# A change to a kernel

A Trainium2 kernel in Tile. Each change is traced through the code before it is run; then its result is given, and at the end why.

## The inputs

From the reference program:

~~~python
D_MODEL = 1024
BATCH = 1
SEQ = 2048
DEPTH = 2
DEC_BATCH = 1
DEC_SEQ = 512
PAST_LEN = 128
N_EVEN = (DEPTH + 1) // 2
N_ODD = DEPTH // 2
A_HEAD_DIM = 128
A_W = D_MODEL // 2
A_HEADS = A_W // A_HEAD_DIM
B_KEY_DIM = 64
B_VAL_DIM = 128
B_HEADS = (D_MODEL // 2) // B_VAL_DIM
B_K_W = B_HEADS * B_KEY_DIM
B_V_W = B_HEADS * B_VAL_DIM
GK_RANK = 16
GLA_GATE_NORM = 16.0
C_HEAD_DIM = 64
C_W = D_MODEL // 2
C_HEADS = C_W // C_HEAD_DIM
C_KV_HEADS = C_HEADS // 4
C_GROUP = C_HEADS // C_KV_HEADS
C_KV_W = C_KV_HEADS * C_HEAD_DIM
WINDOW = 128
ATT_BLOCK = 128
ROPE_THETA = 10000.0
D_HEAD_DIM = 64
D_W = D_MODEL // 2
D_HEADS = D_W // D_HEAD_DIM
W_RANK = 32
A_RANK = 32
RWKV_LN_EPS = 64e-5
CHUNK = 64
ALPHA = (2 * DEPTH) ** 0.25
BETA = (8 * DEPTH) ** -0.25
EV_SIZES = (A_W, A_W, A_W, A_W, A_W, B_K_W, B_K_W, B_V_W, GK_RANK, GK_RANK, B_V_W)
EV_IN = sum(EV_SIZES)
D_SIZES = (D_W, D_W, D_W, W_RANK, W_RANK, A_RANK, D_W)
D_SLAB = sum(D_SIZES)
OD_IN = sum(OD_SIZES)
~~~

The reference program's inputs, by name, type and shape:

~~~text
x_prompt: float32 [1, 2048, 1024]
x_sample: float32 [1, 512, 1024]
c_prompt: float32 [1, 1024]
c_sample: float32 [1, 1024]
ev_w_mod: float32 [1, 1024, 3072]
ev_b_mod: float32 [1, 3072]
ev_w_in: float32 [1, 1024, 4128]
hgrn_lb_logits: float32 [2, 2, 512]
hgrn_norm: float32 [1, 512]
gla_w_gk: float32 [1, 2, 16, 256]
gla_b_gk: float32 [1, 2, 256]
gla_norm: float32 [1, 512]
ev_w_out: float32 [1, 1024, 1024]
ev_ln_g: float32 [1, 1024]
ev_ln_b: float32 [1, 1024]
od_w_mod: float32 [1, 1024, 3072]
od_b_mod: float32 [1, 3072]
od_w_in: float32 [1, 1024, 3424]
swa_sink: float32 [1, 8]
rwkv_mix: float32 [1, 2, 2144]
rwkv_w0: float32 [1, 2, 512]
rwkv_w_w2: float32 [1, 2, 32, 512]
rwkv_a0: float32 [1, 512]
rwkv_a_w2: float32 [1, 32, 512]
rwkv_k_k: float32 [1, 512]
rwkv_k_a: float32 [1, 512]
rwkv_r_k: float32 [1, 512]
rwkv_ln_w: float32 [1, 512]
rwkv_ln_b: float32 [1, 512]
od_w_out: float32 [1, 1024, 1024]
od_ln_g: float32 [1, 1024]
od_ln_b: float32 [1, 1024]
~~~

## The kernel

This version passes the check below. Parts that the changes do not touch are left out, as marked.

~~~python
import math
from contextlib import ExitStack
import numpy as np
import concourse.bass as bass
import concourse.tile as tile
from concourse import mybir
from concourse._compat import with_exitstack
F32 = mybir.dt.float32
F32R = mybir.dt.float32r
I32 = mybir.dt.int32
BF16 = mybir.dt.bfloat16
AF = mybir.ActivationFunctionType
ALU = mybir.AluOpType
PSUM = bass.MemoryType.PSUM
DRAM = bass.MemoryType.DRAM
D = 1024
KT = 8
NB = 512
CH = 128
# ... lines 20 to 32 left out
class Common:
    def __init__(self, ctx, tc, a, seqs):
        self.ctx, self.tc, self.nc, self.a = ctx, tc, tc.nc, a
        self.seqs = seqs
        self.T = sum(n for _, n in seqs)
        self.nblk = self.T // NB
# ... lines 39 to 42 left out
        self.const = ctx.enter_context(tc.tile_pool(name="const", bufs=1))
        self.dram = ctx.enter_context(tc.tile_pool(name="dram", bufs=1, space=DRAM))
        self.lanes = {}
# ... lines 46 to 48 left out
        self.ident = self.load_const("ident", [128, 128])
        self.ones = self.const.tile([128, 128], F32, name="onesm")
        nc.vector.memset(self.ones, 1.0 / 128.0)
    def add(self, lane, gen):
        self.lanes.setdefault(lane, []).append(gen)
    def tick(self, n=1):
        for _ in range(n):
            for q in list(self.lanes.values()):
                while q:
                    try:
                        next(q[0])
                        break
                    except StopIteration:
                        q.pop(0)
    def drain(self, lane=None):
        while any(self.lanes.get(lane, []) if lane else [x for q in self.lanes.values() for x in q]):
# ... lines 65 to 68 left out
    def pool(self, ctx, name, bufs=1, side=None):
        return ctx.enter_context(self.tc.tile_pool(name=name, bufs=bufs, side=side, reuse_waits="tile"))
# ... lines 71 to 74 left out
    def load_const(self, name, shape, src=None):
# ... lines 76 to 82 left out
    def tt(self, out, a, b, op, eng=None):
        (eng or self.nc.vector).tensor_tensor(out=out, in0=a, in1=b, op=op)
    def stt(self, out, a, s, b, op0, op1, eng=None):
        (eng or self.nc.vector).scalar_tensor_tensor(out=out, in0=a, scalar=s, in1=b, op0=op0, op1=op1)
    def ts(self, out, a, s1, s2, op0, op1=None, eng=None):
        eng = eng or self.nc.vector
# ... lines 89 to 92 left out
    def mm(self, out, lhsT, rhs, start=True, stop=True):
        self.nc.tensor.matmul(out=out, lhsT=lhsT, rhs=rhs, start=start, stop=stop)
# ... lines 95 to 97 left out
    def w_tile(self, dram_w, c0, n):
        nc = self.nc
        st = self.wst.tile([128, KT, 128], F32, tag="wst", name="wst")
        nc.sync.dma_start(out=st[:, :, 0:n], in_=dram_w[:, c0:c0 + n].rearrange("(k p) c -> p k c", p=128))
        hi = self.wp.tile([128, KT, 128], F32R, tag="whi", name="whi")
        lo = self.wp.tile([128, KT, 128], F32R, tag="wlo", name="wlo")
        self.act(hi[:, :, 0:n], st[:, :, 0:n], AF.Copy)
        self.tt(lo[:, :, 0:n], st[:, :, 0:n], hi[:, :, 0:n], ALU.subtract, nc.gpsimd)
        return hi, lo, n
    def proj(self, w, h, ticks=1):
        hi, lo, n = w
        hh, hl = h
        ps = self.pp.tile([128, NB], F32, tag="pp", name="pp")
        for k in range(KT):
            if k in (0, 3, 6):
                self.tick(ticks)
            self.mm(ps[0:n], hi[:, k, 0:n], hh[:, k], start=(k == 0), stop=False)
            self.mm(ps[0:n], hi[:, k, 0:n], hl[:, k], start=False, stop=False)
            self.mm(ps[0:n], lo[:, k, 0:n], hh[:, k], start=False, stop=(k == KT - 1))
        return ps
    def mod_init(self):
        nc, a = self.nc, self.a
        S = len(self.seqs)
        c = self.const.tile([128, KT, S], F32, name="cT")
        nc.sync.dma_start(out=c, in_=a["cT"])
        self.cs = self.const.tile([128, KT, S], F32, name="cS")
# ... lines 124 to 127 left out
    def mod_tiles(self, l, w, t0, nt):
        S = len(self.seqs)
        ps = self.pt.tile([128, nt, S], F32, tag="t", name="mps")
# ... lines 131 to 160 left out
    def gate_rows(self, l, pool):
        out = []
        ones = self.const.tile([128, 128], F32, name=f"allones{l}")
# ... lines 164 to 176 left out
    def out_proj(self, l, o_scr, x_src, emit_tile):
        tc, nc, a = self.tc, self.nc, self.a
        with ExitStack() as ctx:
# ... lines 180 to 197 left out
            for b in range(self.nblk):
# ... lines 199 to 203 left out
                for t in range(4):
# ... lines 205 to 210 left out
                    for hf in range(2):
                        cs = slice(hf * NB, hf * NB + NB)
# ... lines 213 to 241 left out
class Even(Common):
# ... lines 243 to 328 left out
        return self.wk.tile([128, n], dt, tag=tag, bufs=bufs, name=tag)
# ... lines 330 to 346 left out
    def silu_from(self, ps, out, tag="sg"):
# ... lines 348 to 350 left out
    def att(self, kf, qf, kb, qb):
        nc = self.nc
        at = self.wk.tile([128, 4, 128], F32, tag="at", bufs=1, name="at")
        bA, bB = self.abuf
        H = 64
        pa = self.pt.tile([128, 4, 128], F32, tag="t", name="pa")
        pb = self.pt.tile([128, 4, 64], F32, tag="t", name="pb")
        for c in range(4):
# ... lines 359 to 361 left out
            A, B, W = slice(o, o + H), slice(o + H, o + CH), slice(o, o + CH)
# ... lines 363 to 378 left out
        ps = self.psum()
# ... lines 380 to 384 left out
    def post(self, o, col, b):
# ... lines 386 to 391 left out
        ps = self.psum()
        self.mm(ps, self.ones, sq)
        rs = self.wt("sq2")
        self.act(rs, ps, AF.Ln, bias=self.eps6)
# ... lines 396 to 410 left out
    def hgrn(self, h):
        nc, a = self.nc, self.a
        W = [self.w_tile(a["w0"], h * 640 + 128 * j, 128) for j in range(5)]
        nch = self.T // CH
        cols = [self.sm.tile([128, nch, 2], F32, tag=f"cl{d}", name=f"cl{d}") for d in range(2)]
        every = slice(0, 128)
        for s, (o0, n) in enumerate(self.seqs):
            live, state = {}, {"z": None, "done": False}
            b0, b1 = o0 // NB, (o0 + n) // NB
            for b in range(b0, b1):
# ... lines 421 to 423 left out
                E, K, Q = {}, {}, {}
# ... lines 425 to 446 left out
                for d in range(2):
                    Q[d] = self.wt("q0", bufs=2) if d == 0 else qb
                    self.stt(Q[d], q, self.nol[:, d, h:h + 1], E[d], ALU.mult, ALU.mult)
                ps = self.proj(W[4], hb)
# ... lines 451 to 453 left out
                self.add("P", self.hgrn_block(h, b, c0, K, Q, vT, oT, dSb, cols, state, b == b1 - 1))
            self.add("B", self.hgrn_back(h, b0, b1, live, cols, state))
    def hgrn_block(self, h, b, c0, K, Q, vT, oT, dSb, cols, state, last):
# ... lines 457 to 463 left out
        at = yield from self.att(K[0], Q[0], K[1], Q[1])
        for d in range(2):
            p = self.psum()
            for c in range(4):
                sl = slice(c * CH, c * CH + CH)
                self.mm(p[:, sl], kt[d][:, sl], vtok[:, sl])
            if d == 0:
                dsf = self.wt("dsf")
                nc.scalar.copy(dsf, p)
            else:
                nc.scalar.copy(dSb, p)
            yield
        po = self.po.tile([128, NB], F32, tag="o", name="po")
        for c in range(4):
            sl = slice(c * CH, c * CH + CH)
# ... lines 479 to 481 left out
            if z is not None:
# ... lines 483 to 488 left out
            self.mm(po[:, sl], vtok[:, sl], at[:, c], start=True, stop=z is None)
            if z is not None:
                self.mm(po[:, sl], st, Q[0][:, sl], start=False, stop=True)
            state["z"] = zn
            yield
        nc.scalar.copy(oT, po)
# ... lines 495 to 497 left out
    def hgrn_back(self, h, b0, b1, live, cols, state):
        nc = self.nc
        while not state["done"]:
            yield
        z = None
        for b in reversed(range(b0, b1)):
            oT, qb, dSb = live[b]
            po = self.po.tile([128, NB], F32, tag="o", name="po")
            lastb = z is None
            for c in reversed(range(4)):
                cc = b * 4 + c
                sl = slice(c * CH, c * CH + CH)
                em, eg = cols[1][:, cc, 0:1], cols[1][:, cc, 1:2]
                zn = self.wk.tile([128, 128], F32, tag="zb", bufs=2, name="zb")
                if z is not None:
# ... lines 513 to 517 left out
                    self.mm(po[:, sl], st, qb[:, sl])
# ... lines 519 to 521 left out
            w = slice(0, 3 * CH) if lastb else slice(0, NB)
            ob = oT[:, w]
            self.tt(ob, po[:, w], ob, ALU.add)
            yield from self.post(oT, h, b)
    def gla(self, h):
        nc, a = self.nc, self.a
        base = 4 * 640 + h * 384
        if h == 0:
            WL = self.w_tile(a["w0"], 4 * 640 + 4 * 384, 32)
        W = [self.w_tile(a["w0"], base + 128 * j, 128) for j in range(3)]
        nch = self.T // CH
        cols = self.sm.tile([128, nch, 2], F32, tag="cl0", name="cl0")
        HF = (slice(0, 64), slice(64, 128))
        for s, (o0, n) in enumerate(self.seqs):
            live, state = {}, {"done": False}
            b0, b1 = o0 // NB, (o0 + n) // NB
            for b in range(b0, b1):
# ... lines 539 to 542 left out
                if h == 0:
                    ps = self.proj(WL, hb)
                    self.act(zl[0:32], ps[0:32], AF.Copy)
                    self.tt(zl[32:64], ps[0:32], zl[0:32], ALU.subtract)
                    nc.scalar.copy(zl[64:96], zl[0:32])
# ... lines 548 to 550 left out
                ps = self.proj(W[1], hb)
                vT = self.wt("vT", bufs=2)
                nc.scalar.copy(vT, ps)
                pz = self.psum()
                self.mm(pz, self.gw[:, h * 128:h * 128 + 128], zl)
# ... lines 556 to 571 left out
                ps = self.proj(W[2], hb)
# ... lines 573 to 575 left out
                ps = self.proj(W[0], hb)
# ... lines 577 to 582 left out
    def gla_block(self, h, k, q, vT, oT, dS, state, last):
# ... lines 584 to 588 left out
        at = yield from self.att(k[0:64], q[0:64], k[64:128], q[64:128])
        p = self.psum()
        for c in range(4):
            sl = slice(c * CH, c * CH + CH)
            self.mm(p[:, sl], kt[:, sl], vtok[:, sl])
        nc.scalar.copy(dS, p)
        yield
        po = self.po.tile([128, NB], F32, tag="o", name="po")
        for c in range(4):
            sl = slice(c * CH, c * CH + CH)
            self.mm(po[:, sl], vtok[:, sl], at[:, c])
        nc.scalar.copy(oT, po)
# ... lines 601 to 603 left out
    def gla_back(self, h, b0, b1, live, cols, state):
        nc = self.nc
        HF = (slice(0, 64), slice(64, 128))
        while not state["done"]:
            yield
        z = [None, None]
        for i in range(4 * (b1 - b0)):
            for d in range(2):
# ... lines 612 to 616 left out
                if z[d] is None:
# ... lines 618 to 626 left out
        for b in range(b0, b1):
            oT, qd, dS = live[b]
            po = self.po.tile([128, NB], F32, tag="o", name="po")
            for c in range(4):
                sl = slice(c * CH, c * CH + CH)
                self.mm(po[:, sl], dS[:, sl], qd[:, sl])
            self.tt(oT, po, oT, ALU.add)
            yield from self.post(oT, 4 + h, b)
def odd_cols():
# ... lines 636 to 641 left out
    base = 1280
    sw = list(range(64, 128)) + list(range(0, 64))
    for p in range(4):
        for off, perm in ((0, None), (512, None), (1024, sw), (1632, sw)):
            o = base + off + 128 * p
            out += [o + j for j in (perm or range(128))]
    out += list(range(base + 1536, base + 1632))
# ... lines 649 to 654 stand in the diff
        nc = self.nc
        self.x1_scr = self.dram.tile([self.T, 1024], F32, name="x1_scr")
        self.h1_scr = self.dram.tile([self.nblk, 2, 128, KT, NB], F32, name="h1_scr")
        def emit(b, t, y, pools):
            wk, sm = pools
# ... lines 660 to 680 left out
            ts = slice(t * 128, t * 128 + 128)
# ... lines 682 to 685 left out
    def get_h1(self, b):
        hh = self.hp.tile([128, KT, NB], F32R, tag="hh", name="hh")
        hl = self.hp.tile([128, KT, NB], F32R, tag="hl", name="hl")
        self.nc.sync.dma_start(out=hh[:].bitcast(F32), in_=self.h1_scr[b, 0])
        self.nc.sync.dma_start(out=hl[:].bitcast(F32), in_=self.h1_scr[b, 1])
        return hh, hl
    def rwkv_consts(self):
# ... lines 693 to 704 left out
        nb = self.nblk
        self.z_scr = self.dram.tile([4, 2, nb, 128, 8, 256], F32, name="z_scr")
        self.v_scr = self.dram.tile([4, 2, nb, 64, 8, 128], F32, name="v_scr")
        self.g_scr = self.dram.tile([4, nb, 128, NB], F32, name="g_scr")
        self.bv_scr = self.dram.tile([4, nb, 128, NB], F32, name="bv_scr")
        self.l_scr = self.dram.tile([nb, 3, 96, NB], F32, name="l_scr")
        self.aq_scr = self.dram.tile([2, nb, 128, 4, NB], F32, name="aq_scr")
        self.ak_scr = self.dram.tile([2, 128, 2, self.T], F32, name="ak_scr")
        self.av_scr = self.dram.tile([2, 128, self.T // 128, 64], F32, name="av_scr")
        self.ag_scr = self.dram.tile([2, nb, 128, 2, NB], F32, name="ag_scr")
        self.ecol = self.const.tile([128, 4, 2, self.T // RC], F32, name="ecol")
# ... lines 716 to 720 left out
    def layer1_proj(self):
        tc, nc, a = self.tc, self.nc, self.a
        T = self.T
        with ExitStack() as ctx:
            mkp = lambda n, b: ctx.enter_context(tc.tile_pool(name=n, bufs=b, space=PSUM, reuse_waits="tile"))
# ... lines 726 to 729 left out
            zp = self.pool(ctx, "zp", 3)
            self.wk = self.pool(ctx, "wk1")
            cp = self.pool(ctx, "cp1")
            lw = cp.tile([96, 3, 512], F32R, name="lw_s")
# ... lines 734 to 741 left out
            rst = cp.tile([128, 8, 65], BF16, name="rst65")
            nc.vector.memset(rst, 1.0)
            nc.vector.memset(rst[:, :, 0:1], 0.0)
            self.rst65 = rst
            self.sfb = []
            for d in range(2):
                t = cp.tile([128, 8, 65], F32, name=f"sf{d}")
# ... lines 749 to 759 stand in the diff
                        h = self.get_h1(b)
# ... lines 761 to 769 stand in the diff
                                nc.gpsimd.memset(t[0:m, 0:1], 0.0)
                            else:
# ... lines 772 to 796 stand in the diff
        T0 = b * NB
        t0 = T0 - self.seqs[self.blk_seq[b]][0]
        if j >= 3:
            sg = self.tmp()
# ... lines 801 to 803 left out
            yield
            return
        m = 64 if j == 2 else 128
        sw = self.tmp()
# ... lines 808 to 816 stand in the diff
            for c in range(4):
                self.tr(vp[:, c * 128:(c + 1) * 128], x[:, c * 128:(c + 1) * 128])
            vt = self.tmp()
            v4 = vt[:, 0:256].rearrange("p (c j) -> p c j", j=64)
            nc.scalar.copy(v4, vp.rearrange("p (c j) -> p c j", j=128)[:, :, 64:128])
# ... lines 822 to 825 left out
        self.tt(xc[0:m], x[0:m], cos[0:m], ALU.mult)
        self.tt(sw[0:m], sw[0:m], sin[0:m], ALU.mult)
# ... lines 828 to 834 left out
        for i, t in enumerate((hi, lo)):
# ... lines 836 to 852 left out
        return self.wk.tile([128, n], dt, tag=tag, bufs=bufs, name=tag)
    def tmp(self):
        return self.wk.tile([128, NB], F32, tag="tmp", bufs=TMP1, name="tmp")
    def rwkv_rows(self, p, b, z):
# ... lines 857 to 859 left out
        H0, H1 = slice(0, 64), slice(64, 128)
        if p == 0:
# ... lines 862 to 870 left out
            for j in range(3):
                r = slice(32 * j, 32 * j + 32)
# ... lines 873 to 883 left out
        ps = self.psum()
        self.mm(ps, self.bones, sq)
# ... lines 886 to 891 left out
        for j in range(3):
# ... lines 893 to 895 left out
            self.mm(ps, self.lw[:, j, p * 128:p * 128 + 128], t)
# ... lines 897 to 914 left out
        nc.scalar.copy(X2[H0], km[H0])
        nc.scalar.copy(X1[H1], km[H1])
# ... lines 917 to 921 left out
        ps = self.psum()
        self.mm(ps, self.swones, t)
# ... lines 924 to 929 left out
        for d in range(2):
# ... lines 931 to 940 left out
            if d == 1:
                vv = self.tmp()
                nc.scalar.copy(vv, v[:, ::-1])
# ... lines 944 to 956 left out
            nc.scalar.copy(vt, vp)
# ... lines 958 to 961 left out
        self.rows_out -= 1
    def layer1_core(self):
        tc, nc, a = self.tc, self.nc, self.a
        with ExitStack() as ctx:
            cp = self.pool(ctx, "cp2")
            lp = self.pool(ctx, "lp2")
            self.wk = self.pool(ctx, "wk2", bufs=2)
            self.ap = self.pool(ctx, "ap2", bufs=2)
            mkp = lambda n, b: ctx.enter_context(tc.tile_pool(name=n, bufs=b, space=PSUM, reuse_waits="tile"))
            pg, pr, pT, pc = mkp("pg", 1), mkp("pr", 1), mkp("pT", 2), mkp("pc", 1)
            self.pa, po2 = mkp("pa", 2), mkp("po2", 1)
            self.po = po2.tile([128, 2, 2, 128], F32, name="pso")
            pcb = pc.tile([128, 2, 4, 64], F32, name="chain")
            self.pt = pr
            mk = cp.tile([128, 2, 64], F32, name="mk")
# ... lines 977 to 1000 stand in the diff
                    for i in range(n // NB):
                        steps.append((p, o0 // NB + i, i == 0))
            N = len(steps)
            data = {}
# ... lines 1005 to 1018 stand in the diff
                            yield
                        cs = slice(4 * hf, 4 * hf + 4)
                        sw = SW[d][u % NS]
                        GB = [lp.tile([128, 4, 128], F32, tag=f"GB{d}{hd}", bufs=4, name="GB") for hd in range(2)]
                        R = lp.tile([128, 4, 128], F32, tag=f"R{d}", bufs=4, name="R")
                        rho = lp.tile([128, 4, 64], F32, tag=f"rho{d}", bufs=4, name="rho")
                        data[n, d, hf] = (GB, R, rho, sw)
                        Z = lp.tile([128, 4, 256], F32, tag="Z", bufs=2, name="Zc")
                        nc.sync.dma_start(out=Z, in_=self.z_scr[p, d, b, :, cs])
                        nc.sync.dma_start(out=rho, in_=self.z_scr[p, d, b, :, cs, 64:128])
                        LR = lp.tile([128, 4, 128], F32, tag="LR", bufs=2, name="LR")
                        for hd in range(2):
                            o = Q[1 - hd]
                            nc.sync.dma_start(out=LR[Q[hd], :, Q[hd]], in_=self.z_scr[p, d, b, Q[hd], cs, 0:64])
                            nc.sync.dma_start(out=sw[hd][o, :, o], in_=self.v_scr[p, d, b, :, cs, o])
                        for hd in range(2):
                            q, o = Q[hd], Q[1 - hd]
# ... lines 1036 to 1042 stand in the diff
                        bk = pr.tile([128, 4, 128], F32, tag="t", name="bk")
                        for c in range(4):
                            self.tr(bk[:, c], Z[:, c, 128:256])
                        for hd in range(2):
                            nc.scalar.copy(GB[hd][:, :, 64:128], bk[:, :, Q[hd]])
                        yield
                        rp = pr.tile([128, 4, 128], F32, tag="t", name="rps")
                        for c in range(4):
                            for hd in range(2):
# ... lines 1052 to 1107 stand in the diff
                for hf in range(2):
                    GB, R, rho, sw = data.pop((n, d, hf))
                    t1 = pT.tile([128, 4, 128], F32, tag="T", name="t1")
                    for c in range(4):
                        self.mm(t1[:, c], tl[:, 4 * hf + c], R[:, c])
                    nc.scalar.copy(sw[0][Q[0]], t1[Q[0]])
                    nc.scalar.copy(sw[1][Q[1]], t1[Q[1]])
# ... lines 1115 to 1117 left out
                    for hd in range(2):
                        q, o = Q[hd], Q[1 - hd]
                        f = pT.tile([128, 4, 128], F32, tag="T", name="fin")
                        for c in range(4):
                            self.mm(f[:, c], sw[hd][:, c], GB[hd][:, c])
                        self.tt(RX[q, :, 0:64], f[q, :, 0:64], rho[q], ALU.add)
                        self.tt(RX[q, :, 64:128], f[q, :, 64:128],
                                self.ident[q, q].unsqueeze(1).to_broadcast([64, 4, 64]), ALU.add)
                        nc.scalar.copy(OH[o], f[o])
                        if hd == 1:
                            unit_rows(sw)
# ... lines 1129 to 1135 left out
            acc_scr = self.dram.tile([2, self.nblk, 128, NB], F32, name="acc_scr")
            def chain(n, d):
# ... lines 1138 to 1140 left out
                od = self.wk.tile([128, NB], F32, tag=f"od{d}", bufs=1, name="od")
                o4 = od.rearrange("p (c t) -> p c t", t=RC)
                if d == 1:
                    o4 = o4[:, ::-1, ::-1]
                for hf in range(2):
                    while (n, d, hf) not in rx:
                        yield
                    RX, OH = rx.pop((n, d, hf))
                    for c in range(4):
# ... lines 1150 to 1153 left out
                        ss = SS[d][ns[d] % 2]
                        ns[d] += 1
                        skip = S0[d] is None
                        if not skip:
                            self.mm(po[:, k:3:2 - k], S0[d], RX[:, c].rearrange("p (a b) -> p a b", b=64))
                            self.tt(ss[Q[1], Q[0]], po[Q[1], 2], OH[Q[1], c, 64:128], ALU.add)
                            self.tt(ss[Q[0], Q[1]], po[Q[0], 2], OH[Q[0], c, 64:128], ALU.add)
                        else:
                            nc.vector.tensor_copy(ss[Q[1], Q[0]], OH[Q[1], c, 64:128])
                            nc.vector.tensor_copy(ss[Q[0], Q[1]], OH[Q[0], c, 64:128])
# ... lines 1164 to 1166 left out
                        tp = po[:, 2:4].rearrange("p a b -> p (a b)")
                        self.tr(tp, ss)
                        s0 = self.wk.tile([128, 128], F32, tag=f"S0{d}", bufs=2, name="S0")
                        gc = b * 8 + 4 * hf + c
                        self.act(s0, tp, AF.Copy, scale=self.ecol[:, p, d, gc:gc + 1])
                        S0[d] = s0
                        yield
                        if k == 1:
                            self.tt(o4[:, 4 * hf + c - 1 + skips:4 * hf + c + 1], po[:, skips:2],
                                    OH[:, c - 1 + skips:c + 1, 0:64], ALU.add)
# ... lines 1177 to 1188 stand in the diff
                yield
            self.add("X", self.attention())
            for n in range(N):
                for d in range(2):
                    self.add(f"T{d}", stageT(n, d))
                    self.add(f"C{d}", chain(n, d))
                self.add("A", stageA(n))
                self.add("I", inverse(n))
            self.drain()
    def rwkv_post(self, p, b, o):
        nc = self.nc
        t1 = lambda: self.wk.tile([128, NB], F32, tag="ptmp", bufs=3, name="ptmp")
        ps = self.psum()
        self.mm(ps, self.bmean, o)
        c = t1()
        self.tt(c, o, ps, ALU.subtract)
        sq = t1()
        self.act(sq, c, AF.Square)
        yield
        ps = self.psum()
        self.mm(ps, self.bmean, sq)
        self.act(sq, ps, AF.Ln, bias=self.eps64)
        self.act(sq, sq, AF.Exp, scale=-0.5)
        g = t1()
        nc.sync.dma_start(out=g, in_=self.bv_scr[p, b])
        yield
        yield
        self.tt(c, c, sq, ALU.mult)
        self.ts(c, c, self.rv[:, 6, p:p + 1], self.rv[:, 7, p:p + 1], ALU.mult, ALU.add)
        yield
        self.tt(c, c, g, ALU.add, nc.gpsimd)
        g = t1()
        nc.sync.dma_start(out=g, in_=self.g_scr[p, b])
        yield
        self.tt(c, c, g, ALU.mult, nc.gpsimd)
        yield
        self.out_split(c, 4 + p, b)
        yield
    def attention(self):
# ... lines 1228 to 1235 left out
        for g in range(2):
            for s, (o0, n) in enumerate(self.seqs):
                for b in range(o0 // NB, (o0 + n) // NB):
                    while self.stepA < 2 * u:
# ... lines 1240 to 1242 left out
    def attend(self, g, b, s0, s1, msk, snk, nsk):
        nc, ap = self.nc, self.ap
        w0, w1 = max(b * NB - 128, s0), min(b * NB + NB + 128, s1)
        K = ap.tile([128, 2, 768], F32R, tag="kw", bufs=1, name="kw")
        nc.sync.dma_start(out=K[:, :, 0:w1 - w0].bitcast(F32), in_=self.ak_scr[g, :, :, w0:w1])
        V = ap.tile([128, 6, 64], F32, tag="vw", bufs=1, name="vw")
        nc.sync.dma_start(out=V[:, 0:(w1 - w0) // 128], in_=self.av_scr[g, :, w0 // 128:w1 // 128])
        yield
        for qt in range(4):
# ... lines 1252 to 1254 left out
            ts = slice(qt * 128, qt * 128 + 128)
# ... lines 1256 to 1263 left out
            for hd in range(4):
                ps = self.pa.tile([128, 384], F32, tag="s", name="score")
                for i in range(2):
                    self.mm(ps[:, 0:nk], q[:, hd], K[:, i, k0 - w0:k1 - w0], start=(i == 0), stop=(i == 1))
                sp = ap.tile([128, 384], F32, tag="sp", name="sp")
                h = 4 * g + hd
                nc.vector.tensor_tensor_reduce(sp[:, 0:nk], ps[:, 0:nk], msk[:, m0:m0 + nk], -0.125,
                                               nsk[:, h:h + 1], ALU.add, ALU.min, nm[:, hd:hd + 1])
                pr = ap.tile([128, 384], F32, tag="pr", bufs=5, name="pr")
# ... lines 1273 to 1279 stand in the diff
            self.tt(den, den, se, ALU.add)
            rd = ap.tile([128, 4], F32, tag="rd", name="rd")
            nc.vector.reciprocal(out=rd, in_=den)
            po = self.po[:, qt % 2]
# ... lines 1284 to 1290 stand in the diff
                pT = ap.tile([128, 384], F32, tag="pT", name="pT")
                nc.scalar.copy(pT[:, 0:nk], pt[:, 0:nk])
                yield
                r = slice(64 * (hd % 2), 64 * (hd % 2) + 64)
                for i in range(nt):
                    self.mm(po[r, hd // 2], V[:, (k0 - w0) // 128 + i], pT[:, i * 128:(i + 1) * 128],
# ... lines 1297 to 1303 left out
            for i, t in enumerate((yh, yl)):
                nc.sync.dma_start(out=self.o_scr[b, i, :, 2 * g:2 * g + 2, ts], in_=t[:].bitcast(F32))
            yield
    def run_all(self, y):
# ... lines 1308 to 1312 left out
        self.o_scr = self.dram.tile([self.nblk, 2, 128, KT, NB], F32, name="o1_scr")
# ... lines 1314 to 1320 left out
def prep(inputs, tp=2048, ts=512):
    f = lambda x: np.ascontiguousarray(np.asarray(x))
    g = {k: np.asarray(v) for k, v in inputs.items()}
    r = {}
    x = np.concatenate([g["x_prompt"][0][:tp], g["x_sample"][0][:ts]], 0)
    r["x"] = f(x)
    r["xT"] = f(x.T)
    c = np.concatenate([g["c_prompt"], g["c_sample"]], 0)
    r["cT"] = f(c.reshape(2, 8, 128).transpose(2, 1, 0))
    r["ident"] = np.eye(128, dtype=np.float32)
    jj, ii = np.meshgrid(np.arange(128) % 64, np.arange(64), indexing="ij")
    top = np.arange(128)[:, None] < 64
    r["mask_a"] = f(np.where(top, jj <= ii, jj >= ii).astype(np.float32))
    r["mask_b"] = f(np.where(top, jj >= ii, jj <= ii).astype(np.float32))
    for l, p in ((0, "ev"), (1, "od")):
        r[f"wmod{l}"] = f(g[p + "_w_mod"][0])
        bm = g[p + "_b_mod"][0]
        r[f"bmodT{l}"] = f(bm.reshape(24, 128).T)
        r[f"wout{l}"] = f(g[p + "_w_out"][0])
        r[f"lng{l}"] = f(np.broadcast_to(g[p + "_ln_g"][0], (128, 1024)))
        r[f"lnb{l}"] = f(np.broadcast_to(g[p + "_ln_b"][0], (128, 1024)))
# ... lines 1342 to 1344 left out
    r["norm0"] = f(np.concatenate([g["hgrn_norm"][0], g["gla_norm"][0]]).reshape(8, 128).T)
    gk = g["gla_w_gk"][0]
    gw = np.zeros((32, 4, 2, 64), np.float32)
    for d in range(2):
        gw[16 * d:16 * d + 16, :, d, :] = gk[d].reshape(16, 4, 64)
    r["gla_w"] = f(np.tile(gw.reshape(32, 512), (3, 1)))
# ... lines 1351 to 1353 left out
    r["w1"] = f(g["od_w_in"][0][:, c1])
    mx = g["rwkv_mix"][0][:, c1[1280:] - 1280]
    mx = np.concatenate([mx, np.zeros((2, 32), np.float32)], 1)
    r["mix"] = f(mx.reshape(2, 17, 128).transpose(2, 1, 0))
    sw = np.concatenate([np.arange(64, 128), np.arange(64)])
    pr = lambda v: v.reshape(4, 128).T
    ps = lambda v: v.reshape(4, 128)[:, sw].T
    r["rvec"] = f(np.stack([pr(g["rwkv_w0"][0][0]), pr(g["rwkv_w0"][0][1]), pr(g["rwkv_a0"][0]), pr(g["rwkv_k_k"][0]),
                            pr(g["rwkv_k_a"][0]), pr(g["rwkv_r_k"][0]), ps(g["rwkv_ln_w"][0]),
                            ps(g["rwkv_ln_b"][0])], 1))
    l2 = np.stack([g["rwkv_w_w2"][0][0], g["rwkv_w_w2"][0][1], g["rwkv_a_w2"][0]], 1)
    r["lora2"] = f(np.tile(l2, (3, 1, 1)))
    hd = np.arange(128) // 64
    r["bones"] = f((hd[:, None] == hd[None]).astype(np.float32))
# ... lines 1368 to 1374 stand in the diff
    inv = np.float32(10000.0) ** (-np.arange(0, 64, 2, dtype=np.float32) / np.float32(64))
    ang = np.arange(2048, dtype=np.float32)[:, None] * inv[None]
    r["cos"] = f(np.tile(np.cos(ang).T, (4, 1)).astype(np.float32))
    sn = np.sin(ang).T
    r["sin"] = f(np.concatenate([-sn, sn, -sn, sn], 0).astype(np.float32))
    wo = g["od_w_out"][0].copy()
    rows = np.arange(1024)
# ... lines 1382 to 1389 left out
def kernel(**inputs):
# ... lines 1391 to 1394 left out
    a = {n: nc.dram_tensor(n, v.shape, F32, kind="ExternalInput").ap() for n, v in arrays.items()}
# ... lines 1396 to 1400 left out
~~~

## The check

Each version is built for the chip and then run in the instruction-level simulator with its race detector on. The run must end, and the outputs must be finite and agree with the reference within bounds. A version can fail by a data race, a semaphore race, a deadlock, NaN or inf, wrong values, a read of memory that it has not written, or a refusal by the build. The simulator fills memory that was never written with NaN and refuses most reads of bytes that still belong to an earlier tile. Tile gives a tile its slot at its first write; tiles of one tag take their slots in the order in which the code first writes them, while other ready work may be reordered; a deadlock over slots is found when the kernel is built.

## Change 1, to the kernel above

~~~diff
--- before.py
+++ after.py
@@ -649,6 +649,7 @@
     return np.array(out)
 RC = 64
 TMP1 = 8
+COSB = 1
 DEC = math.exp(-0.5)
 class Odd(Even):
     def odd_emit(self):
@@ -749,11 +750,16 @@
                 nc.vector.memset(t, 0.0)
                 self.sfb.append(t)
             self.rows_out = 0
-            for p in range(4):
-                base = 1280 + 512 * p
-                if p == 0:
-                    WL = self.w_tile(a["w1"], 1280 + 2048, 96)
-                W = {j: self.w_tile(a["w1"], base + 128 * j, 128) for j in (1, 0, 2, 3)}
+            at = [(g, j) for g in range(2) for j in (2, 0, 1, 3, 4)]
+            passes = [(0, []), (1, at[0:1]), (2, at[1:2]), (3, at[2:3]), (None, at[3:7]), (None, at[7:10])]
+            for p, al in passes:
+                rj = [] if p is None else ([4] if p == 0 else []) + [1, 0, 2, 3]
+                W = {}
+                for j in rj:
+                    W[j] = self.w_tile(a["w1"], 1280 + 2048, 96) if j == 4 else \
+                        self.w_tile(a["w1"], 1280 + 512 * p + 128 * j, 128)
+                for g, j in al:
+                    W[g, j] = self.w_tile(a["w1"], 640 * g + 128 * j, 128)
                 for s, (o0, n) in enumerate(self.seqs):
                     prev = None
                     for b in range(o0 // NB, (o0 + n) // NB):
@@ -761,9 +767,9 @@
                         z = {}
                         while self.rows_out > 1:
                             self.tick()
-                        for j in ([4] if p == 0 else []) + [1, 0, 2, 3]:
+                        for j in rj:
                             m = 96 if j == 4 else 128
-                            ps = self.proj(WL if j == 4 else W[j], h)
+                            ps = self.proj(W[j], h)
                             t = zp.tile([128, NB + 2], F32, tag=f"z{j}", bufs=2 if j == 4 else 3, name=f"z{j}")
                             nc.scalar.copy(t[0:m, 1:NB + 1], ps[0:m])
                             if prev is None:
@@ -772,25 +778,23 @@
                                 nc.gpsimd.tensor_copy(t[0:m, 0:1], prev[1][j][0:m, NB:NB + 1])
                                 nc.gpsimd.tensor_copy(prev[1][j][0:m, NB + 1:NB + 2], t[0:m, 1:2])
                             z[j] = t
-                        if prev is not None:
+                        if prev is not None and rj:
                             self.add("R", self.rwkv_rows(p, *prev))
                             self.rows_out += 1
                         prev = (b, z)
-                    for j, t in prev[1].items():
-                        nc.gpsimd.memset(t[:, NB + 1:NB + 2], 0.0)
-                    self.add("R", self.rwkv_rows(p, *prev))
-                    self.rows_out += 1
-            for g in range(2):
-                W = {j: self.w_tile(a["w1"], 640 * g + 128 * j, 128) for j in (2, 0, 1, 3, 4)}
-                for b in range(self.nblk):
-                    h = self.get_h1(b)
-                    for j in (2, 0, 1, 3, 4):
-                        while len(self.lanes["R"]) > 3:
-                            self.tick()
-                        ps = self.proj(W[j], h)
-                        x = zp.tile([128, NB + 2], F32, tag=f"z{j % 4}", bufs=3, name="x")[:, 0:NB]
-                        nc.scalar.copy(x, ps)
-                        self.add("R", self.attn_rows(g, b, j, x))
+                        for g, j in al:
+                            while len(self.lanes.get("R", [])) > 3:
+                                self.tick()
+                            ps = self.proj(W[g, j], h)
+                            tag = "z4" if rj else f"z{al.index((g, j))}"
+                            x = zp.tile([128, NB + 2], F32, tag=tag, bufs=2 if rj else 3, name="x")[:, 0:NB]
+                            nc.scalar.copy(x, ps)
+                            self.add("R", self.attn_rows(g, b, j, x))
+                    if rj:
+                        for j, t in prev[1].items():
+                            nc.gpsimd.memset(t[:, NB + 1:NB + 2], 0.0)
+                        self.add("R", self.rwkv_rows(p, *prev))
+                        self.rows_out += 1
             self.drain()
     def attn_rows(self, g, b, j, x):
         nc, a = self.nc, self.a
@@ -808,9 +812,9 @@
         for r in range(0, m, 32):
             o = r + 32 if r % 64 == 0 else r - 32
             nc.sync.dma_start(out=sw[o:o + 32], in_=x[r:r + 32])
-        cos = self.wk.tile([128, NB], F32, tag="cos", bufs=1, name="cos")
+        cos = self.wk.tile([128, NB], F32, tag="cos", bufs=COSB, name="cos")
         nc.sync.dma_start(out=cos, in_=a["cos"][:, t0:t0 + NB])
-        sin = self.wk.tile([128, NB], F32, tag="sin", bufs=1, name="sin")
+        sin = self.wk.tile([128, NB], F32, tag="sin", bufs=COSB, name="sin")
         nc.sync.dma_start(out=sin, in_=a["sin"][:, t0:t0 + NB])
         if j == 2:
             vp = self.psum()
@@ -977,24 +981,30 @@
             nc.sync.dma_start(out=mk, in_=a["mk"])
             mS = mk[:, 0:1].to_broadcast([128, 4, 64])
             mI = mk[:, 1:2].to_broadcast([128, 4, 64])
-            mL = cp.tile([64, 32, 32], F32, name="mkl")
-            nc.sync.dma_start(out=mL, in_=a["mkl"])
+            mb = cp.tile([128, 4, 16], F32, name="mkb")
+            nc.sync.dma_start(out=mb, in_=a["mkb"])
+            M0, M1, MO = (mb[:, i:i + 1].to_broadcast([128, 8, 16]) for i in range(3))
+            ME = [mb[:, 3:4, i:i + 1].to_broadcast([128, 8, 16]) for i in range(2)]
             Q = (slice(0, 64), slice(64, 128))
             B1, B2 = (slice(0, 32), slice(64, 96)), (slice(32, 64), slice(96, 128))
-            def zeroed(name, shape):
+            NS = 4
+            every = slice(0, 128)
+            def zeroed(name, shape, eng):
                 t = cp.tile(shape, F32, name=name)
-                nc.gpsimd.memset(t, 0.0)
+                eng.memset(t, 0.0)
                 return t
-            NS = 4
-            TL = [zeroed(f"TL{d}", [128, 8, 128]) for d in range(2)]
-            SS = [[zeroed(f"SS{d}{i}", [128, 128]) for i in range(2)] for d in range(2)]
-            SW = [[[zeroed(f"SW{d}{i}{h}", [128, 4, 128]) for h in range(2)] for i in range(NS)] for d in range(2)]
+            TL = [zeroed(f"TL{d}", [128, 8, 128], nc.vector) for d in range(2)]
+            SS = [[zeroed(f"SS{d}{i}", [128, 128], nc.vector) for i in range(2)] for d in range(2)]
+            SW = [[[cp.tile([128, 4, 128], F32, name=f"SW{d}{i}{h}") for h in range(2)] for i in range(NS)] for d in range(2)]
             def unit_rows(sw):
                 for h in range(2):
                     nc.gpsimd.tensor_copy(sw[h][Q[h]], self.ident[Q[h]].unsqueeze(1).to_broadcast([64, 4, 128]))
-            for d in range(2):
-                for i in range(NS):
-                    unit_rows(SW[d][i])
+            for i in range(NS):
+                for d in range(2):
+                    for h in range(2):
+                        o = Q[1 - h]
+                        (nc.vector, nc.gpsimd)[h].memset(SW[d][i][h][o, :, Q[h]], 0.0)
+                        nc.scalar.copy(SW[d][i][h][Q[h]], self.ident[Q[h]].unsqueeze(1).to_broadcast([64, 4, 128]))
             steps = []
             for p in range(4):
                 for s, (o0, n) in enumerate(self.seqs):
@@ -1005,14 +1015,16 @@
             doneA, doneI = [False] * N, [False] * N
             nT = [0, 0]
             self.stepA = 0
-            lms = [self.dram.tile([64, 32, 32], F32, name=f"lm{i}") for i in range(2)]
-            tms = [self.dram.tile([64, 32, 32], F32, name=f"tm{i}") for i in range(2)]
+            lms = [self.dram.tile([2, 8, 128, 16], F32, name=f"lm{i}") for i in range(2)]
+            tms = [self.dram.tile([2, 8, 128, 16], F32, name=f"tm{i}") for i in range(2)]
             def stageA(n):
                 p, b, _ = steps[n]
                 self.stepA = n
                 for d in range(2):
-                    LT = lp.tile([128, 8, 64], F32, tag=f"LT{d}", bufs=2, name="LT")
-                    data[n, d] = LT
+                    LD = lp.tile([128, 8, 32], F32, tag="LD", bufs=2, name="LD")
+                    OF = lp.tile([128, 8, 32], F32, tag=f"OF{d}", bufs=2, name="OF")
+                    LO = lp.tile([128, 8, 32], F32, tag=f"LO{d}", bufs=2, name="LO")
+                    data[n, d] = (OF, LO)
                     for hf in range(2):
                         u = 2 * n + hf
                         while nT[d] < u - NS + 1:
@@ -1036,7 +1048,9 @@
                             ps = pg.tile([128, 4, 128], F32, tag="g", name="gram")
                             for c in range(4):
                                 self.mm(ps[:, c], Z[q, c, 128:256], Z[q, c, 0:128])
-                            nc.scalar.copy(LT[q, cs], ps[q, :, 0:64])
+                            for i, blk in enumerate((B1[hd], B2[hd])):
+                                nc.scalar.copy(LD[blk, cs], ps[blk, :, 32 * i:32 * i + 32])
+                            nc.scalar.copy(OF[B1[hd], cs], ps[B1[hd], :, 32:64])
                             self.tt(GB[hd][:, :, 0:64], ps[:, :, 64:128], mI, ALU.mult)
                             self.tt(LR[o, :, q], ps[o, :, 0:64], mS[o], ALU.mult)
                             yield
@@ -1052,56 +1066,75 @@
                                 self.mm(rp[Q[hd], c], LR[:, c, Q[hd]], sw[hd][:, c])
                         nc.scalar.copy(R, rp)
                         yield
-                    for g in range(4):
-                        q = slice(32 * g, 32 * g + 32)
-                        f0 = 32 * (g % 2)
-                        l0 = d * 32 + g * 8
-                        nc.sync.dma_start(out=lms[n % 2][l0:l0 + 8].rearrange("c s t -> s c t"), in_=LT[q, :, f0:f0 + 32])
+                    LC = lp.tile([128, 8, 16], F32, tag="LC", bufs=2, name="LC")
+                    L1 = lp.tile([128, 8, 16], F32, tag="L1", bufs=1, name="L1")
+                    self.tt(LC, LD[:, :, 0:16], M0, ALU.mult)
+                    self.tt(L1, LD[:, :, 16:32], M1, ALU.mult)
+                    self.tt(LC, LC, L1, ALU.add)
+                    nc.sync.dma_start(out=lms[n % 2][d].rearrange("c p t -> p c t"), in_=LC)
+                    nc.vector.memset(LO[:, :, 0:16], 0.0)
+                    self.tt(LO[:, :, 16:32], LD[:, :, 16:32], MO, ALU.mult)
                 doneA[n] = True
             def inverse(n):
                 while not doneA[n]:
                     yield
-                A = self.wk.tile([64, 32, 32], F32, tag="A", bufs=1, name="A")
-                nc.sync.dma_start(out=A, in_=lms[n % 2])
+                A = self.wk.tile([128, 16, 16], F32, tag="A", bufs=2, name="A")
+                nc.sync.dma_start(out=A, in_=lms[n % 2].rearrange("d c (g s) t -> (d c g) s t", s=16))
                 yield
-                self.tt(A, A, mL, ALU.mult, nc.gpsimd)
-                yield
-                tp = self.wk.tile([64, 256], F32, tag="tp", bufs=1, name="tp")
-                for j in range(30, 0, -1):
-                    w = 31 - j
+                tp = self.wk.tile([128, 64], F32, tag="tp", bufs=1, name="tp")
+                for j in range(14, 0, -1):
+                    w = 15 - j
                     t3 = tp[:, 0:j * w].rearrange("p (a b) -> p a b", b=w)
-                    self.tt(t3, A[:, 0:j, j:j + 1].to_broadcast([64, j, w]),
-                            A[:, j:j + 1, j + 1:32].to_broadcast([64, j, w]), ALU.mult)
-                    self.tt(A[:, 0:j, j + 1:32], A[:, 0:j, j + 1:32], t3, ALU.add)
-                    if j % 3 == 0:
+                    self.tt(t3, A[:, 0:j, j:j + 1].to_broadcast([128, j, w]),
+                            A[:, j:j + 1, j + 1:16].to_broadcast([128, j, w]), ALU.mult)
+                    self.tt(A[:, 0:j, j + 1:16], A[:, 0:j, j + 1:16], t3, ALU.add)
+                    if j % 5 == 0:
                         yield
-                nc.vector.memset(A[:].rearrange("p a b -> p (a b)")[:, 0:1024:33], 1.0)
-                nc.sync.dma_start(out=tms[n % 2], in_=A)
+                nc.vector.memset(A[:].rearrange("p a b -> p (a b)")[:, 0:256:17], 1.0)
+                nc.sync.dma_start(out=tms[n % 2].rearrange("d c (g s) t -> (d c g) s t", s=16), in_=A)
                 doneI[n] = True
             def stageT(n, d):
                 while not doneI[n]:
                     yield
-                tl, LT = TL[d], data.pop((n, d))
-                for g in range(4):
-                    q = slice(32 * g, 32 * g + 32)
-                    l0 = d * 32 + g * 8
-                    nc.sync.dma_start(out=tl[q, :, q], in_=tms[n % 2][l0:l0 + 8].rearrange("c s t -> s c t"))
-                tt = self.wk.tile([128, 8, 32], F32, tag="TT", bufs=2, name="TT")
+                tl, (OF, LO) = TL[d], data.pop((n, d))
+                TC = lp.tile([128, 8, 16], F32, tag="TC", bufs=2, name="TC")
+                nc.sync.dma_start(out=TC, in_=tms[n % 2][d].rearrange("c p t -> p c t"))
+                yield
+                small = lambda tag: lp.tile([128, 8, 32], F32, tag=tag, bufs=2, name=tag)
+                te, tt, xs = small("TE"), small("TT"), small("XS")
                 for i in range(2):
-                    nc.vector.transpose(out=tt[B1[i]], in_=tl[B1[i], :, B1[i]])
+                    self.tt(te[:, :, 16 * i:16 * i + 16], TC, ME[i], ALU.mult)
+                nc.vector.transpose(out=tt, in_=te)
+                x = pT.tile([128, 8, 32], F32, tag="T", name="px")
+                for c in range(8):
+                    for g in range(4):
+                        q = slice(32 * g, 32 * g + 32)
+                        self.mm(x[q, c], LO[q, c], tt[q, c])
+                nc.scalar.copy(xs, x)
+                yield
+                y = pT.tile([128, 8, 32], F32, tag="T", name="py")
+                for c in range(8):
+                    for g in range(4):
+                        q = slice(32 * g, 32 * g + 32)
+                        self.mm(y[q, c], xs[q, c], te[q, c])
+                self.tt(te, te, y, ALU.add)
+                for i in range(2):
+                    nc.vector.transpose(out=tt[B1[i]], in_=te[B1[i]])
+                    nc.scalar.copy(tl[B2[i], :, B2[i]], te[B2[i]])
+                    nc.gpsimd.tensor_copy(tl[B1[i], :, B1[i]], te[B1[i]])
                 yield
                 x = pT.tile([128, 8, 32], F32, tag="T", name="px")
                 for c in range(8):
                     for i in range(2):
-                        self.mm(x[B2[i], c], LT[B1[i], c, 32:64], tt[B1[i], c])
-                xs = self.wk.tile([128, 8, 32], F32, tag="XS", bufs=2, name="XS")
+                        self.mm(x[B2[i], c], OF[B1[i], c], tt[B1[i], c])
+                xs = small("XS")
                 nc.scalar.copy(xs[B2[0]], x[B2[0]])
                 nc.vector.tensor_copy(xs[B2[1]], x[B2[1]])
                 yield
                 y = pT.tile([128, 8, 32], F32, tag="T", name="py")
                 for c in range(8):
                     for i in range(2):
-                        self.mm(y[B1[i], c], xs[B2[i], c], tl[B2[i], c, B2[i]])
+                        self.mm(y[B1[i], c], xs[B2[i], c], te[B2[i], c])
                 nc.scalar.copy(tl[B1[0], :, B2[0]], y[B1[0]])
                 nc.vector.tensor_copy(tl[B1[1], :, B2[1]], y[B1[1]])
                 yield
@@ -1177,12 +1210,14 @@
                 nb_ = b if d == 0 else self.flip(b)
                 if (p, nb_) in acc:
                     acc.remove((p, nb_))
-                    o1 = self.wk.tile([128, NB], F32, tag="oacc", bufs=1, name="oacc")
+                    while len(self.lanes.get("post", [])) > 1:
+                        yield
+                    o1 = self.wk.tile([128, NB], F32, tag="oacc", bufs=2, name="oacc")
                     nc.sync.dma_start(out=o1, in_=acc_scr[p % 2, nb_])
                     yield
                     yield
-                    self.tt(od, od, o1, ALU.add, nc.gpsimd)
-                    self.add("post", self.rwkv_post(p, nb_, od))
+                    self.tt(o1, od, o1, ALU.add, nc.gpsimd)
+                    self.add("post", self.rwkv_post(p, nb_, o1))
                 else:
                     nc.sync.dma_start(out=acc_scr[p % 2, nb_], in_=od)
                     acc.add((p, nb_))
@@ -1273,7 +1308,8 @@
                 nc.scalar.activation(out=pr[:, 0:nk], in_=sp[:, 0:nk], func=AF.Exp, bias=nm[:, hd:hd + 1],
                                      scale=-1.0, accum_out=den[:, hd:hd + 1])
                 P.append(pr)
-                yield
+                if hd % 2:
+                    yield
             se = ap.tile([128, 4], F32, tag="se", name="se")
             self.tt(se, nm, snk[:, 4 * g:4 * g + 4], ALU.add)
             self.act(se, se, AF.Exp)
@@ -1284,7 +1320,6 @@
             for hd in range(4):
                 pr = P[hd]
                 self.ts(pr[:, 0:nk], pr[:, 0:nk], rd[:, hd:hd + 1], None, ALU.mult)
-                yield
                 pt = self.pa.tile([128, 384], F32, tag="s", name="pt")
                 for i in range(nt):
                     self.tr(pt[:, i * 128:(i + 1) * 128], pr[:, i * 128:(i + 1) * 128])
@@ -1368,7 +1403,10 @@
     r["swones"] = f((hd[:, None] != hd[None]).astype(np.float32))
     j6, t6 = np.meshgrid(np.arange(128) % 64, np.arange(64), indexing="ij")
     r["mk"] = f(np.stack([j6 < t6, j6 <= t6], 1).astype(np.float32))
-    r["mkl"] = f(np.broadcast_to(np.triu(np.ones((32, 32), np.float32), 1), (64, 32, 32)))
+    p16, j16 = np.meshgrid(np.arange(128), np.arange(16), indexing="ij")
+    even = p16 % 32 < 16
+    r["mkb"] = f(np.stack([even & (j16 > p16 % 16), ~even & (j16 > p16 % 16), even, even == (j16 == 0)],
+                          1).astype(np.float32))
     ii, jj = np.meshgrid(np.arange(128), np.arange(384), indexing="ij")
     r["amask"] = f(np.where(np.abs(jj - 128 - ii) <= 128, 0.0, -1e30).astype(np.float32))
     r["sink"] = f(np.broadcast_to(g["swa_sink"][0], (128, 8)))
~~~

### Trace

**Step 1. The hunks in order.**
- `COSB = 1` names the existing buffer count of tags `cos` and `sin`.
- `layer1_proj` runs six passes that mix rwkv and attention columns. It touches the weight tiles, `z0`..`z4` and lane `R`.
- Setup in `layer1_core`: `mkl` becomes `mkb` [128,4,16]; `SW` is no longer zeroed whole; memsets move engines.
- `stageA` replaces `LT` with `LD`, `OF`, `LO`, `LC`, `L1`; `lms`/`tms` become [2,8,128,16].
- `inverse` solves 16×16 blocks; `stageT` joins 16 to 32 with matmuls in `pT`, then 32 to 64.
- `chain` throttles on `post`, gives `oacc` two buffers and writes the sum into `o1`.
- `attend` loses yields; `prep` builds `mkb`.

**Step 2. Is every column projected once, within the old weight count?**
`at` has ten entries. The slices 0:1, 1:2, 2:3, 3:7 and 7:10 cover each once. Weights per pass are 5, 5, 5, 5, 4, 3; the earlier code held five at p = 0. The readers of a pass are all written before the next pass loads. With `rj` empty, `prev[1]` is never indexed, and both `rwkv_rows` additions are guarded.

**Step 3. Can two `z4` slots deadlock?**
In passes 1 to 3 `x` takes tag `z4`, bufs 2, the same count as `j == 4` in pass 0. For a middle block b, `while self.rows_out > 1` leaves at most attn(b-2), rwkv(b-2), attn(b-1) in `R`. Adding rwkv(b-1) makes four, and `while len(self.lanes.get("R", [])) > 3` ticks until attn(b-2) is popped. So only x(b-1) and x(b) are live.

At the sequence change, block 4 finds attn(3) and rwkv(3) and adds x(4): two live.

Pass 0 into pass 1 is tighter. Block 1 can see rwkv(4) of p = 0, attn(0) and rwkv(0), length three, so that loop does not tick. By then about 30 ticks have run through `proj`, and the p = 0 slab work sits near the head of `rwkv_rows`. The exact yields are left out. Later work that is ready may also be reordered ahead of a waiting copy. No cycle is visible.

In the last two passes the tags are `z0`..`z3`, bufs 3, matching. At most one rwkv generator remains at a block's start, and at most four attention tiles spread over the tags.

**Step 4. Do the masks select the right blocks?**
`np.stack` of four [128,16] arrays on axis 1 gives [128,4,16]. `M0` keeps even 16-row groups with j > p%16, `M1` the odd groups, and `MO` the even rows. Plane 3 is `even == (j16 == 0)`: column 0 is even, column 1 is odd, so `ME[0]` and `ME[1]` are right. The broadcasts start from [128,1,16] and [128,1,1].

**Step 5. Is all of `LD` written before it is read?**
For hd = 0 the copies write rows 0:32 from columns 0:32 and rows 32:64 from columns 32:64; hd = 1 writes rows 64:128 likewise. Two `hf` trips fill eight chunks. `OF` gets only the `B1` rows, and only `OF[B1[i], c]` is read. `LO` columns 0:16 are memset and 16:32 written whole.

**Step 6. The scratch layouts.**
`lms[n % 2][d]` stores (c, p, t). Reading `(d c g) s t` gives strides 16384, 2048, 256, which merge into 128 rows of 256 elements. The write-back and `TC` load invert it. Reuse at n+2: `while nT[d] < u - NS + 1` at u = 2n+4 asks for 2n+1. The increment is left out; counted per half, it puts `TC`, `OF` and `LO` reads of step n earlier in the code.

**Step 7. The recursion.**
j runs from 14 to 1 with w = 15-j; j = 14 gives 14×1, j = 7 gives 56, j = 1 gives 14. All fit 64 columns. The diagonal `0:256:17` has 16 entries. `LC` is masked strictly upper, so the missing mask in `inverse` costs nothing.

**Step 8. The new 16-to-32 join.**
`te` is blockdiag(T1, T2) and `tt` its per-block transpose. `x` = LO^T·tt puts (T1·L12)^T lower left; `y` = xs^T·te puts T1·L12·T2 upper right. That is the missing block of (I-L)^-1, with the plus sign of the recursion. All of `x` and `y` is written. The Trainium skill's VectorE page says that its transpose works in independent 32×32 blocks, which is what [128,8,32] needs.

**Step 9. Do four row tiles collide in one bank?**
Tile g reads rows 32g and writes partitions 32g in the same bank. The Tile rules warn about different row tiles in one bank. The skill's PSUM page reports the measured error for one bank × quadrant and says different quadrants of a bank may be accessed together; here each row tile has its own quadrant. Flags with `start` clear only that quadrant, and nothing accumulates. This is the least certain hardware point.

**Step 10. Slots in `stageT`.**
Each lane holds one `pT` tile at a time, copied out before its yield, so `T0` and `T1` use two. `XS` is allocated twice per step, but the first is last read by the first `y`, before the second's first write. `TE` and `TT` hold one per lane.

**Step 11. `TL` and `SW` contents.**
`TL` stays zeroed; `B1` and `B2` diagonals are copied from the completed `te`, and the upper block from `y`. Lower parts remain zero.
In `SW`, rows `Q[h]` get identity, rows `o` columns `Q[h]` get zero, and `sw[hd][o, :, o]` is filled by DMA before `rp` reads `sw[hd][:, c]`. That covers every byte. GpSimd operands here are all in SBUF.

**Step 12. `oacc`.**
Both chains can pass the throttle with one post running, giving a third `o1`. The running post reads `o` only before its first yield, and `tick` starts the next generator in the tick that pops the last. So the older `o1` is already released, and `post` never waits on a chain.

**Step 13. `attend` and space.**
Dropping yields changes only interleaving; `pa` reuse stays in code order. In layer 1 core, the tiles grow by about 2 KiB (`LT`, old `A`, `mkl`, `TT`, `XS` leave). The pool total cannot be formed.

**Step 14. Weighing.**
No fault is certain. What remains is space, the pass 0 to pass 1 `z4` handover, and row tiles sharing a bank. The riskiest new access is `self.mm(x[q, c], LO[q, c], tt[q, c])`, closed by each `q` owning its own quadrant. The forecast is a pass.

Verdict before the run: it passes the check (chance of passing: 80 in 100).

### Result

The version passed the check.

## Why change 1 passed

A near version deadlocked:

~~~text
DeadlockException: Deadlock detected!
Tile od_31418 (needed by I-31421, InstTensorCopy from kernel.py::1197) is waiting for a slot of tag 'od1' of pool 'wk2' (bufs=1); all of that tag's slots are held by od_30361.
Tile rho_31499 (needed by I-31502, InstDMACopy from kernel.py::1040) is waiting for a slot of tag 'rho0' of pool 'lp2' (bufs=4); all of that tag's slots are held by rho_29719, rho_29865, rho_30594, rho_30760.
Tile LO_32389 (needed by I-32933, InstMemset from kernel.py::1075) is waiting for a slot of tag 'LO0' of pool 'lp2' (bufs=2); all of that tag's slots are held by LO_30590, LO_31495.
[cut]
~~~

From that version to this one:

~~~diff
--- before.py
+++ after.py
@@ -1211,10 +1211,12 @@
                 if (p, nb_) in acc:
                     acc.remove((p, nb_))
-                    o1 = self.wk.tile([128, NB], F32, tag="oacc", bufs=1, name="oacc")
+                    while len(self.lanes.get("post", [])) > 1:
+                        yield
+                    o1 = self.wk.tile([128, NB], F32, tag="oacc", bufs=2, name="oacc")
                     nc.sync.dma_start(out=o1, in_=acc_scr[p % 2, nb_])
                     yield
                     yield
-                    self.tt(od, od, o1, ALU.add, nc.gpsimd)
-                    self.add("post", self.rwkv_post(p, nb_, od))
+                    self.tt(o1, od, o1, ALU.add, nc.gpsimd)
+                    self.add("post", self.rwkv_post(p, nb_, o1))
                 else:
                     nc.sync.dma_start(out=acc_scr[p % 2, nb_], in_=od)
~~~

The place most likely to break was the slot of `od`. Its tag is `od{d}` with `bufs=1`, so the next `od` of that direction can be first written only after every access to the old one.

In the near version `self.add("post", self.rwkv_post(p, nb_, od))` hands `od` to another lane. The post lane is serial, and `rwkv_post` reads its argument before its first `yield`; a queued post has not read it yet. Lane `C{d}` can meanwhile start the next chain and write a new `od`. The message shows this wait: `od_31418` needs tag `od1`, held by `od_30361`. The stalled `rho0` and `LO0` tiles are likely downstream; the message is cut, so the full cycle is likely, not shown.

Here `self.tt(o1, od, o1, ALU.add, nc.gpsimd)` is the last reader of `od`, inside the chain that wrote it. `C{d}` is serial, so that read precedes the next `od` in code. The post holds `o1` instead: `oacc` has two buffers, and `while len(self.lanes.get("post", [])) > 1` keeps a chain from taking another `o1` while two or more posts are in the lane.

The kernel before the change also gave `od` to the post. No line protected it; its slower pacing, with more yields in `inverse` and `attend`, likely did. The rule comes from the code and Tile's slot handling; the message confirms the holder.

On a chip. No chip run of this version is shown, and a pass in the simulator leaves that open.

The trace in hindsight. Step 12 came nearest: it tested the throttle and `oacc`, and its count holds, since a third `o1` arises only when the running post has already read its own. It never named `od`, whose single slot was the real risk, so the pass was reached without the main reason. Step 13's 2 KiB recounts: 21,504 bytes per partition leave and 23,552 arrive. The result settles, for the build and simulator, space and the `z4` handover of step 3. Steps 3, 6 and 10 rested partly on left-out lines. Step 9 extends a page statement about two engines to row tiles of TensorE, and step 14 goes too far in calling that access closed; the same page quotes AWS barring different row tiles from one bank at once, and a simulator pass leaves that open.

To carry over. When a change alters the pacing of generator lanes, check each tile with one buffer that is handed to another lane: either its last read is written before the next tile of that tag is first written, or that read is free to be reordered ahead of that write, depending neither on it nor on work behind it, or spare buffers, here with a throttle, cover the queue.
